# A change to a kernel

A Trainium2 kernel in raw Bass. Each change is traced through the code before it is run; then its result is given, and at the end why.

## The inputs

From the reference program:

~~~python
D_MODEL = 1024
BATCH = 1
SEQ = 512
DEPTH = 1
EXPAND = 2
D_MIX = EXPAND * D_MODEL
HEAD_DIM = 64
D_SSM = D_MIX // 2
D_ATT = D_MIX - D_SSM
H_SSM = D_SSM // HEAD_DIM
H_ATT = D_ATT // HEAD_DIM
SSM_GROUPS = 2
SSM_HPG = H_SSM // SSM_GROUPS
D_STATE = 128
CONV_K = 4
CONV_DIM = D_SSM + 2 * SSM_GROUPS * D_STATE
SSD_CHUNK = 128
DT_MIN = 0.001
DT_MAX = 0.1
ATT_BLOCK = 128
N_EXPERT_GROUPS = 4
EXPERTS_PER_GROUP = 8
N_EXPERTS = N_EXPERT_GROUPS * EXPERTS_PER_GROUP
D_EXPERT = D_MODEL // 4
TOP_K_IN_GROUP = 2
EPS = 1e-6
OFF_Z = 0
OFF_XBC = OFF_Z + D_SSM
OFF_DT = OFF_XBC + CONV_DIM
OFF_Q = OFF_DT + H_SSM
OFF_K = OFF_Q + D_ATT
OFF_V = OFF_K + D_ATT
OFF_F = OFF_V + D_ATT
IN_COLS = OFF_F + H_ATT
kernel_name = "hybrid_ssd_fox_hmoe"
_drawn_inputs = setup_inputs
def setup_inputs(seed: int = 0) -> dict:
    key = jax.random.key(seed)
    ks = jax.random.split(key, 24)
    f32 = jnp.float32
    nrm = lambda k, shp, sc: (jax.random.normal(k, shp, f32) * sc).astype(f32)
    gain = lambda k, shp: 1.0 + 0.05 * jax.random.normal(k, shp, f32)
    dt0 = jnp.exp(jax.random.uniform(ks[5], (DEPTH, H_SSM), f32, np.log(DT_MIN), np.log(DT_MAX)))
    return {
        "x": jax.random.normal(ks[0], (BATCH, SEQ, D_MODEL), f32),
        "norm_mix_w": gain(ks[1], (DEPTH, D_MODEL)),
        "w_in": nrm(ks[2], (DEPTH, D_MODEL, IN_COLS), D_MODEL ** -0.5),
        "conv_w": nrm(ks[3], (DEPTH, CONV_K, CONV_DIM), CONV_K ** -0.5),
        "conv_b": nrm(ks[4], (DEPTH, CONV_DIM), 0.01),
        "dt_bias": dt0 + jnp.log(-jnp.expm1(-dt0)),
        "a_log": jnp.log(jax.random.uniform(ks[6], (DEPTH, H_SSM), f32, 1.0, 16.0)),
        "d_skip": gain(ks[7], (DEPTH, H_SSM)),
        "ssm_norm_w": gain(ks[8], (DEPTH, D_SSM)),
        "q_norm_w": gain(ks[9], (DEPTH, HEAD_DIM)),
        "k_norm_w": gain(ks[10], (DEPTH, HEAD_DIM)),
        "fox_f_bias": 3.0 + 0.5 * jax.random.normal(ks[11], (DEPTH, H_ATT), f32),
        "att_out_norm_w": gain(ks[12], (DEPTH, D_ATT)),
        "w_out": nrm(ks[13], (DEPTH, D_MIX, D_MODEL), D_MIX ** -0.5),
        "norm_ffn_w": gain(ks[14], (DEPTH, D_MODEL)),
        "w_router_group": nrm(ks[15], (DEPTH, D_MODEL, N_EXPERT_GROUPS), D_MODEL ** -0.5),
        "b_router_group": nrm(ks[16], (DEPTH, N_EXPERT_GROUPS), 0.01),
        "w_router_expert": nrm(ks[17], (DEPTH, D_MODEL, N_EXPERTS), D_MODEL ** -0.5),
        "b_router_expert": nrm(ks[18], (DEPTH, N_EXPERTS), 0.01),
        "w_expert_gate": nrm(ks[19], (DEPTH, N_EXPERTS, D_MODEL, D_EXPERT), D_MODEL ** -0.5),
        "w_expert_up": nrm(ks[20], (DEPTH, N_EXPERTS, D_MODEL, D_EXPERT), D_MODEL ** -0.5),
        "w_expert_down": nrm(ks[21], (DEPTH, N_EXPERTS, D_EXPERT, D_MODEL), D_EXPERT ** -0.5),
    }
def setup_inputs(seed=0):
    import zlib
    import numpy as np
    out = dict(_drawn_inputs(seed))
    spreads = {}
    factors = {'conv_b': 4.764, 'b_router_group': 7.827, 'b_router_expert': 6.448}
    for name, (base, spread) in spreads.items():
        noise = np.random.default_rng([zlib.crc32(name.encode()), seed]).standard_normal(out[name].shape)
        drawn = base * np.exp(spread * noise) if base else spread * noise
        out[name] = __import__('jax').numpy.asarray(drawn.astype(out[name].dtype))
    for name, factor in factors.items():
        out[name] = (out[name] * factor).astype(out[name].dtype)
    return out
~~~

## The kernel

This version passes the check below. Parts that the changes do not touch are left out, as marked.

~~~python
from contextlib import ExitStack
import concourse.bass as bass
from concourse import mybir
ALU = mybir.AluOpType
ACT = mybir.ActivationFunctionType
AX = mybir.AxisListType.X
F32 = mybir.dt.float32
F32R = mybir.dt.float32r
BF16 = mybir.dt.bfloat16
I32 = mybir.dt.int32
P = 128
D = 1024
T = 512
TC = T // P
KC = D // P
H = 16
HD = 64
# ... lines 18 to 25 left out
NG, NEG = 4, 8
NE = NG * NEG
DE = 256
# ... lines 29 to 35 left out
RAW = 6
HL = 10
BLOCKS = ([("xbc", 2), ("xbc", 0), ("xbc", 1), ("z", 0), ("z", 1), ("q", 0), ("q", 1), ("k", 0), ("k", 1),
           ("v", 0), ("v", 1), ("so", 0), ("so", 1), ("ao", 0), ("ao", 1)])
NSLOT = len(BLOCKS) * KC
N_XBC, N_Z, N_QK, N_V, N_SO, N_AO, N_END = 0, 12, 20, 36, 44, 52, 60
FEAT = [8, 9, 10, 11, 0, 1, 2, 3, 4, 5, 6, 7]
TRANSPOSED = [n for n in range(12) if FEAT[n] < 10]
T_X, T_QK, T_SY, T_P, T_AY, T_XN, T_END = 8, 18, 34, 42, 106, 114, 122
NU = TC * H
CV_MIX, CV_SSM, CV_ATT, CV_TAP, CV_CB, CV_Q, CV_K, CV_N = 0, 8, 16, 24, 72, 84, 85, 86
def hybrid_layer(nc, x, norm_mix_w, w_in, conv_w, conv_b, dt_bias, a_log, d_skip, ssm_norm_w, q_norm_w, k_norm_w,
# ... lines 48 to 50 left out
    xn_dram = nc.dram_tensor("xn_rows", [T, D], F32).ap()
    slots_dram = nc.dram_tensor("slots", [T * NE, 4], I32).ap()
    slots_by_pos = slots_dram.rearrange("(s e) w -> s (e w)", e=NE)
    with ExitStack() as ctx:
        uid = [0]
        def sb(name, shape, dt=F32, where=ctx):
            return where.enter_context(nc.sbuf_tensor("s_" + name, shape, dt))
        def overlay(name, kbytes, *groups):
            got = {}
            for group in groups:
                with ExitStack() as inner:
                    for n, shape, dt in group:
                        got[n] = sb(n, shape, dt, inner)
            sb(name, [P, kbytes * 256])
            return got
        sems = {}
        def sem(name):
            if name not in sems:
                sems[name] = ctx.enter_context(nc.semaphore(name))
            return sems[name]
# ... lines 71 to 81 stand in the diff
        m.update(overlay("region_s", 51,
                         [("hTl", [P, KC, T], F32R), ("Btm", [P, TC, 256], F32), ("BC", [P, 4, T], F32),
                          ("up", [P, 2, T + 3], F32), ("acc", [P, 2, T], F32), ("xs", [P, 2, T], F32), ("dtfT", [32, T], F32)],
                         [("pad_s", [P, 28 * 256], F32), ("dec", [P, 2, BLK], F32), ("M", [P, 2, BLK], F32), ("Xs", [P, DS], F32),
                          ("Hst", [P, DS], F32), ("y", [P, DS], F32), ("yo", [P, BLK], F32), ("cbs", [P, 256], F32)],
                         [("gu0", [P, 2, 2, KC, DE], F32), ("dn0", [P, 2, 2, D], F32)]))
        m.update(overlay("region_t", 14,
                         [("sq", [P, BLK], F32), ("qn", [P, 2, BLK], F32), ("slot_init", [P, 512], I32),
# ... lines 90 to 100 stand in the diff
        zs = sb("zs", [P, TC, D])
        ident, tri, stri, ones = (sb(n, [P, P]) for n in ("ident", "tri", "stri", "ones"))
        ident_b, mask_ssd, mask_att = (sb(n, [P, P], BF16) for n in ("ident_b", "mask_ssd", "mask_att"))
        hsel = sb("hsel", [96, 32], BF16)
        crow = sb("crow", [96, T], BF16)
        cvec = sb("cvec", [P, CV_N])
        qkw = sb("qkw", [P, 1])
        eps = sb("eps", [P, 1])
        brow = sb("brow", [P, 32])
        alog, dskip = sb("alog", [P, H]), sb("dskip", [P, H])
        rbias = sb("rbias", [P, NG + NE])
        sp, lf, cum, tot = (sb(n, [P, TC, 32]) for n in ("sp", "lf", "cum", "tot"))
        ncum, ecum, dte, etot = (sb(n, [P, TC, H]) for n in ("ncum", "ecum", "dte", "etot"))
        ea = sb("ea", [P, H])
        ssq, rln, rx = (sb(n, [P, 4]) for n in ("ssq", "rln", "rx"))
        yss, yln, rs_s = (sb(n, [P, 4]) for n in ("yss", "yln", "rs_s"))
        ass, aln, rs_a = (sb(n, [P, 4]) for n in ("ass", "aln", "rs_a"))
        fss, fln, rf = (sb(n, [P, 4]) for n in ("fss", "fln", "rf"))
        qss, qr = (sb(n, [P, 16, 8]) for n in ("qss", "qr"))
        nmax, rsum, rinv = (sb(n, [P, NU]) for n in ("nmax", "rsum", "rinv"))
# ... lines 121 to 131 stand in the diff
        most_i = sb("most_i", [P, 1], I32)
        slots = m["slots"]
        slot = m["slot"]
        spare = sb("spare", [1, 1])
        ps = [ctx.enter_context(nc.psum_tensor(f"bank{i}", [P, 512], F32)) for i in range(8)]
        raw, wh, wl = m["raw"], m["wh"], m["wl"]
        xin, hTf, hTh, hTl = m["xin"], m["hTf"], m["hTh"], m["hTl"]
        qT, kT, X, ya = m["qT"], m["kT"], m["X"], m["ya"]
        Btm, BC, up, acc, xs = m["Btm"], m["BC"], m["up"], m["acc"], m["xs"]
        dec, M, Xs, Hst, y, yo, cbs = (m[n] for n in ("dec", "M", "Xs", "Hst", "y", "yo", "cbs"))
        Pe, PT, yTf = m["Pe"], m["PT"], m["yTf"]
# ... lines 143 to 151 stand in the diff
            return ap.unsqueeze(len(ap.shape)).broadcast_to(list(shape))
        def slot_source(i):
            kind, j = BLOCKS[i // KC]
# ... lines 155 to 160 left out
        def pass_read(eng, n):
            if n < N_Z:
                eng.wait_ge(sem("up_copied"), n + 1)
            elif n < N_QK:
                eng.wait_ge(sem("z_silu"), n - N_Z + 1)
            elif n < N_V:
                eng.wait_ge(sem("qk_scaled"), n - N_QK + 1)
            elif n < N_SO:
                eng.wait_ge(sem("v_copied"), n - N_V + 1)
            else:
                eng.wait_ge(sem("residual_added"), n - N_SO + 1)
        def slot_read(eng, i):
            b, k = divmod(i, KC)
            if k < KC - 1:
                eng.wait_ge(sem("slot_used"), b * (KC - 1) + k + 1)
            else:
                eng.wait_ge(sem("pass_done"), 4 * b + 4)
        def low_made(eng, what, i):
            eng.wait_ge(sem(f"{what}_low_{'dve' if i % 2 else 'pool'}"), i // 2 + 1)
        def low_part(eng, what, i, low, full, high):
            eng.wait_ge(sem(what + "_high"), i + 1)
# ... lines 182 to 195 left out
        def t_read(eng, i):
            if i < T_X:
                eng.wait_ge(sem("hT_scaled"), i + 1)
            elif i < T_QK:
                eng.wait_ge(sem("x_rows"), i - T_X + 1)
            elif i < T_SY:
                eng.wait_ge(sem("qkT_stored"), i - T_QK + 1)
            elif i < T_P:
                eng.wait_ge(sem("yT_scaled"), i - T_SY + 1)
            elif i < T_AY:
                pt_stored(eng, i - T_P)
# ... lines 207 to 213 stand in the diff
            return ps[2 + i % 2]
        def load_weight_slot(sp, i):
            if i >= RAW:
                low_made(sp, "w", i - RAW)
            sp.dma_start(raw[:, i % RAW, :], slot_source(i)).then_inc(sem(f"raw_in{i % RAW}"), 16)
# ... lines 219 to 222 left out
        def load_gate_up(sp, p, b, wrap=False):
            e = p % NPAIR if wrap else p
            for half in range(2):
                for which, w in ((0, w_expert_gate), (1, w_expert_up)):
                    src = w[0][bass.ds(e + half * NPAIR, 1)].rearrange("e (k p) f -> p (e k) f", p=P)
                    sp.dma_start(m[f"gu{b}"][:, half, which, :, :], src).then_inc(sem(f"gu_in{b}"), 16)
        def load_down(sp, p, b, wrap=False):
            e = p % NPAIR if wrap else p
            for half in range(2):
                src = w_expert_down[0][bass.ds(e + half * NPAIR, 1)].rearrange("e (k p) n -> p (e k) n", p=P)
                sp.dma_start(m[f"dn{b}"][:, half, :, :], src).then_inc(sem(f"dn_in{b}"), 16)
        def load_experts(sp, p, b, free, wrap=False):
# ... lines 235 to 238 left out
        def experts(eng, expert):
# ... lines 240 to 244 left out
            eng.wait_ge(sem("most_known"), 1)
# ... lines 246 to 252 left out
        def _(sp):
# ... lines 254 to 258 left out
            for i in range(N_AO // 4 * KC):
# ... lines 260 to 262 left out
            sp.dma_start(zs[:, :, :], x.rearrange("(c p) d -> p c d", p=P)).then_inc(sem("residual_in"), 16)
            for i in range(N_AO // 4 * KC, NSLOT):
                load_weight_slot(sp, i)
# ... lines 266 to 281 stand in the diff
                load_experts(sp, it * 2 + 1, 0, it * 2)
                load_experts(sp, it * 2 + 2, 1, it * 2 + 1)
            load_experts(sp, NPAIR - 1, 0, NPAIR - 2)
            sp.wait_ge(sem("most_known"), 1)
# ... lines 286 to 296 left out
        def _(pool):
            count = [0]
            def step():
                count[0] += 1
                return count[0]
            pool.memset(ones[:], 1.0).then_inc(sem("const_ones"), 1)
            pool.memset(ident[:], 0.0).then_inc(sem("pool_seq"), 1)
            pool.wait_ge(sem("pool_seq"), step())
# ... lines 305 to 312 left out
            pool.tensor_copy(ident_b[:], ident[:]).then_inc(sem("pool_seq"), 1)
            pool.wait_ge(sem("pool_seq"), step())
            pool.memset(mask_ssd[:], 0.0).then_inc(sem("pool_seq"), 1)
            pool.wait_ge(sem("pool_seq"), step())
            pool.memset(mask_att[:], 0.0).then_inc(sem("pool_seq"), 1)
            pool.wait_ge(sem("pool_seq"), step())
            pool.affine_select(out=mask_ssd[:], in_=mask_ssd[:], compare_op=ALU.is_ge, fill=MASKED, base=0,
                               pattern=[[1, P]], channel_multiplier=-1).then_inc(sem("pool_seq"), 1)
            pool.wait_ge(sem("pool_seq"), step())
            pool.affine_select(out=mask_att[:], in_=mask_att[:], compare_op=ALU.is_ge, fill=MASKED, base=0,
                               pattern=[[-1, P]], channel_multiplier=1).then_inc(sem("pool_seq"), 1)
            pool.wait_ge(sem("pool_seq"), step())
            pool.memset(hsel[:], 0.0).then_inc(sem("pool_seq"), 1)
            pool.wait_ge(sem("pool_seq"), step())
            for part in range(3):
                last = pool.affine_select(out=hsel[:], in_=hsel[:], compare_op=ALU.not_equal, fill=1.0, base=-32 * part,
                                          pattern=[[-1, 32]], channel_multiplier=1)
                if part < 2:
                    last.then_inc(sem("pool_seq"), 1)
                    pool.wait_ge(sem("pool_seq"), step())
            last.then_inc(sem("const_masks"), 1)
            pool.iota(iota[:], [[1, NE]], base=0, channel_multiplier=0, allow_small_or_imprecise_dtypes=True)\
                .then_inc(sem("pool_seq"), 1)
            pool.wait_ge(sem("pool_seq"), step())
# ... lines 337 to 342 stand in the diff
            pool.memset(init[:].rearrange("p (s w) -> p s w", w=4)[:, :, 1], NO_ROW).then_inc(sem("pool_seq"), 1)
            pool.wait_ge(sem("pool_seq"), step())
            pool.dma_start(slots_dram.rearrange("(p s) w -> p (s w)", p=P), init[:]).then_inc(sem("slots_cleared"), 16)
# ... lines 346 to 360 left out
            def gate(c):
                pool.wait_ge(sem("y_whole"), 2 * c + 2)
                pool.wait_ge(sem("z_silu"), TC + c + 1)
                pool.tensor_tensor(zs[:, c, :], y[:], zs[:, c, :], ALU.mult).then_inc(sem("gated"), 1)
# ... lines 365 to 384 left out
            pool.wait_ge(sem("payload_ready"), 1)
            for k in range(2):
                for c in range(TC):
                    pool.indirect_dma_start(
                        out=slots_dram[:, :], out_offset=bass.IndirectOffsetOnAxis(ap=dest_i[:, k, c:c + 1], axis=0),
                        in_=pay[:, k, c, :], in_offset=None).then_inc(sem("slots_moved"), 16)
            pool.wait_ge(sem("slots_moved"), 16 * (2 * TC))
            pool.wait_ge(sem("xn_out"), 16 * TC)
            def held(n):
                pool.wait_ge(sem("pool_seq"), n + count[0])
                pool.tensor_tensor(spare[0:1, 0:1], ones[0:1, 0:1], ones[0:1, 0:1], ALU.mult).then_inc(sem("pool_seq"), 1)
            def gather(p, r4, n):
# ... lines 397 to 404 left out
                pool.tensor_copy(slot[:, r4, :], slots[:, bass.ds(p, 1), :].rearrange("p a w -> p (a w)"))\
                    .then_inc(sem("pool_seq"), 1)
# ... lines 407 to 410 left out
            def gather_more(p, r4, n, row):
# ... lines 412 to 423 left out
                pool.indirect_dma_start(out=m["xg"][:, j, :], out_offset=None, in_=xn_dram[:, :],
                                        in_offset=bass.IndirectOffsetOnAxis(ap=slot[:, r4, 0:1], axis=0))\
                    .then_inc(sem(f"xg_in{j}"), 16)
            def scatter(p, r4, n):
# ... lines 428 to 431 left out
                pool.wait_ge(sem("y_scaled_dve"), p + 1)
                held(n)
# ... lines 434 to 440 stand in the diff
            pool.wait_ge(sem("slots_moved"), 16 * (2 * TC + 2))
            gather(0, 0, 0)
# ... lines 443 to 453 left out
            pool.wait_ge(sem("most_known"), 1)
# ... lines 455 to 465 left out
        def _(act):
# ... lines 467 to 471 left out
            for r, w in ((CV_Q, q_norm_w), (CV_K, k_norm_w)):
                for half in range(2):
                    act.dma_start(vecs[r:r + 1, half * HD:(half + 1) * HD], w[0:1, :]).then_inc(sem("vec_in"), 16)
# ... lines 475 to 478 left out
            act.dma_start(rbias[:, 0:NG], b_router_group[0].partition_broadcast(P)).then_inc(sem("rbias_in"), 16)
            act.dma_start(rbias[:, NG:], b_router_expert[0].partition_broadcast(P)).then_inc(sem("rbias_in"), 16)
# ... lines 481 to 494 left out
            for k in range(KC):
                act.wait_ge(sem("hT_scaled"), k + 1)
                act.activation(hTh[:, k, :], hTf[:, k, :], ACT.Copy).then_inc(sem("hT_high"), 1)
# ... lines 498 to 524 left out
                act.wait_ge(sem("pass_done"), n + 1)
# ... lines 526 to 538 left out
                act.wait_ge(sem("pass_done"), n + 1)
# ... lines 540 to 543 left out
                act.wait_ge(sem("pass_done"), N_QK + i + 1)
# ... lines 545 to 590 left out
                act.wait_ge(sem("pass_done"), n + 1)
# ... lines 592 to 600 left out
            def y_high(k, group):
                act.wait_ge(sem("yT_scaled"), group * KC + k + 1)
                if k == 0:
                    act.wait_ge(sem("pass_done"), N_SO - 1 if group == 0 else N_AO - 1 + 1)
                hi = (hTh, m["ayTh"])[group]
                act.activation(hi[:, k, :], yTf[:, k % 2, :], ACT.Copy).then_inc(sem("yT_high"), 1)
            for k in range(KC):
                y_high(k, 0)
            for n in range(N_SO, N_AO):
                act.wait_ge(sem("pass_done"), n + 1)
# ... lines 611 to 618 left out
            def pt_store(v):
                n = P * (v // H + 1)
                act.wait_ge(sem("p_transposed"), v + 1)
                if v >= 2:
                    act.wait_ge(sem("pv_done"), v - 1)
                act.activation(PT[:, v % 2, 0:n], tbank(T_P + v)[:, 0:n], ACT.Copy).then_inc(sem("pt_stored_act"), 1)
# ... lines 625 to 631 left out
            for c in range(TC):
# ... lines 633 to 635 left out
                else:
                    act.wait_ge(sem("p_transposed"), NU)
# ... lines 638 to 640 left out
            for k in range(KC):
                if k == 0:
                    act.wait_ge(sem("s_done"), NU)
                y_high(k, 1)
            for n in range(N_AO, N_AO + 4):
                act.wait_ge(sem("pass_done"), n + 1)
                highs_after(n)
            act.preload_act_table_set("natural_log")
            act.dma_start(m["wffn"][:], norm_ffn_w[0].partition_broadcast(P)).then_inc(sem("wffn_in"), 16)
            act.dma_start(wr[:, :, 0:NG], w_router_group[0].rearrange("(k p) g -> p k g", p=P)).then_inc(sem("wr_in"), 16)
            act.dma_start(wr[:, :, NG:], w_router_expert[0].rearrange("(k p) g -> p k g", p=P)).then_inc(sem("wr_in"), 16)
            for c in range(TC):
                act.wait_ge(sem("residual_added"), 12 + c + 1)
                if c:
                    act.wait_ge(sem("f_squared"), c)
                act.activation(m["xnT"][:, 0:2, :].rearrange("p k t -> p (k t)"), zs[:, c, :], ACT.Square, accum_out=fss[:, c:c + 1]).then_inc(sem("f_squared"), 1)
            act.wait_ge(sem("f_squared"), TC)
# ... lines 658 to 667 stand in the diff
            act.activation(e2, e2, ACT.Exp).then_inc(sem("pair_exp"), 1)
            def expert(p, r4, first=False):
                j = r4 % 2
# ... lines 671 to 673 left out
                act.activation(m["xgT"][:, j, 0:4, :].rearrange("p k t -> p (k t)"), ps[2][:], ACT.Copy).then_inc(sem("xgT_act"), 1)
# ... lines 675 to 677 left out
                act.activation(m["sg"][:], ps[j][:, 0:DE], ACT.Silu).then_inc(sem("gate_silu"), 1)
# ... lines 679 to 685 left out
        def _(pe):
            pe.wait_ge(sem("const_ident"), 1)
            pe.wait_ge(sem("vec_in"), 16 * 9)
            pe.transpose(ps[7][:, 0:CV_N], vecs[:], ident[0:CV_N, 0:CV_N]).then_inc(sem("cvec_done"), 1)
# ... lines 690 to 705 left out
            def one_pass(n):
# ... lines 707 to 710 left out
                if n in (N_AO, N_AO + 1):
                    pe.wait_ge(sem("ya_stored"), 6 + n - N_AO + 1)
# ... lines 713 to 732 left out
                last.then_inc(sem("pass_done"), 1)
# ... lines 734 to 747 left out
            def small_cums():
# ... lines 749 to 751 left out
                flat = lf[:].rearrange("p c h -> p (c h)")
# ... lines 753 to 891 left out
            def pv(v):
# ... lines 893 to 905 left out
                last.then_inc(sem("pv_done"), 1)
            pe.wait_ge(sem("v_copied"), 8)
            pe.wait_ge(sem("qkT_stored"), 16)
            for v in range(NU + 3):
                if v < NU:
                    scores(v)
                if 1 <= v <= NU:
# ... lines 913 to 915 left out
            pe.wait_ge(sem("ya_stored"), 8)
            for k in range(KC):
# ... lines 918 to 942 stand in the diff
                if not first or j:
                    pe.wait_ge(sem("xgT_act"), p)
                    pe.wait_ge(sem("xgT_dve"), p)
                for k in range(KC):
                    last = pe.transpose(ps[2 + k // 4][:, (k % 4) * P:(k % 4 + 1) * P], m["xg"][:, j, k * P:(k + 1) * P], ident[:])
# ... lines 948 to 982 left out
        def _(dve):
            count = [0]
            def step():
                count[0] += 1
                return count[0]
            dve.memset(eps[:], EPS).then_inc(sem("eps_set"), 1)
            dve.wait_ge(sem("eps_set"), 1)
            dve.memset(up[:, :, 0:3], 0.0).then_inc(sem("dve_seq"), 1)
            dve.wait_ge(sem("dve_seq"), step())
# ... lines 992 to 994 left out
            dve.scalar_tensor_tensor(out=qkw[:], in0=cvec[:, CV_Q:CV_Q + 1], scalar=HD ** -0.5, in1=cvec[:, CV_K:CV_K + 1],
                                     op0=ALU.mult, op1=ALU.mult).then_inc(sem("qkw_known"), 1)
# ... lines 997 to 1014 left out
                .then_inc(sem("dve_seq"), 1)
            dve.wait_ge(sem("dve_seq"), step())
            dve.tensor_scalar(u[:, :, H:], u[:, :, H:], -1.0, None, ALU.mult).then_inc(sem("dve_seq"), 1)
            dve.wait_ge(sem("dve_seq"), step())
# ... lines 1019 to 1024 left out
            dve.reciprocal(rw[:], w1[:]).then_inc(sem("dve_seq"), 1)
            dve.wait_ge(sem("dve_seq"), step())
            dve.scalar_tensor_tensor(out=cor[:], in0=w1[:], scalar=-1.0, in1=ew[:], op0=ALU.add, op1=ALU.subtract)\
                .then_inc(sem("dve_seq"), 1)
            dve.wait_ge(sem("dve_seq"), step())
            dve.tensor_tensor(cor[:], cor[:], rw[:], ALU.mult).then_inc(sem("dve_seq"), 1)
            dve.wait_ge(sem("dve_seq"), step())
            dve.wait_ge(sem("dt_ln"), 1)
            dve.tensor_tensor(sp[:], ab[:], cor[:], ALU.subtract).then_inc(sem("dve_seq"), 1)
            dve.wait_ge(sem("dve_seq"), step())
            dve.scalar_tensor_tensor(out=sp[:], in0=u[:], scalar=0.0, in1=sp[:], op0=ALU.max, op1=ALU.add)\
                .then_inc(sem("dve_seq"), 1)
            dve.wait_ge(sem("dve_seq"), step())
# ... lines 1038 to 1040 left out
                .then_inc(sem("dve_seq"), 1)
            dve.wait_ge(sem("dve_seq"), step())
# ... lines 1043 to 1045 left out
            dve.tensor_copy(cum[:], ps[7][:, 0:P].rearrange("p (c h) -> p c h", c=TC)).then_inc(sem("dve_seq"), 1)
            dve.wait_ge(sem("dve_seq"), step())
            dve.tensor_copy(tot[:], ps[7][:, P:2 * P].rearrange("p (c h) -> p c h", c=TC)).then_inc(sem("dve_seq"), 1)
            dve.wait_ge(sem("dve_seq"), step())
            for c in range(TC - 1):
                dve.tensor_tensor(cum[:, c + 1:, H:], cum[:, c + 1:, H:],
                                  tot[:, c:c + 1, H:].broadcast_to([P, TC - 1 - c, H]), ALU.add).then_inc(sem("dve_seq"), 1)
                dve.wait_ge(sem("dve_seq"), step())
            dve.tensor_scalar(cum[:, :, H:], cum[:, :, H:], -1.0, None, ALU.mult).then_inc(sem("dve_seq"), 1)
            dve.wait_ge(sem("dve_seq"), step())
            dve.tensor_scalar(ncum[:], cum[:, :, 0:H], -1.0, None, ALU.mult).then_inc(sem("dve_seq"), 1)
            dve.wait_ge(sem("dve_seq"), step())
            dve.tensor_tensor(res[:, :, 0:H], tot[:, :, 0:H], cum[:, :, 0:H], ALU.subtract).then_inc(sem("ends_known"), 1)
            dve.wait_ge(sem("ends_known"), 1)
            dve.tensor_copy(cb3[:, :, 0:32], cum[:]).then_inc(sem("dve_seq"), 1)
            dve.wait_ge(sem("dve_seq"), step())
            dve.tensor_tensor(u[:], cum[:], cb3[:, :, 0:32], ALU.subtract).then_inc(sem("dve_seq"), 1)
            dve.wait_ge(sem("dve_seq"), step())
            dve.tensor_copy(cb3[:, :, 32:64], u[:]).then_inc(sem("dve_seq"), 1)
            dve.wait_ge(sem("dve_seq"), step())
            dve.tensor_tensor(u[:], u[:], cb3[:, :, 32:64], ALU.subtract).then_inc(sem("dve_seq"), 1)
            dve.wait_ge(sem("dve_seq"), step())
# ... lines 1068 to 1084 left out
                    .then_inc(sem("dve_seq"), 1)
                dve.wait_ge(sem("dve_seq"), step())
# ... lines 1087 to 1089 left out
                        ins.then_inc(sem("dve_seq"), 1)
                        dve.wait_ge(sem("dve_seq"), step())
# ... lines 1092 to 1151 left out
                        .then_inc(sem("dve_seq"), 1)
                    dve.wait_ge(sem("dve_seq"), step())
# ... lines 1154 to 1186 left out
            def add_residual(i):
                n = N_SO + i
                dve.wait_ge(sem("pass_done"), n + 1)
# ... lines 1190 to 1205 left out
            def row_max(v):
                n = P * (v // H + 1)
                dve.wait_ge(sem("s_done"), v + 1)
                dve.tensor_reduce(nmax[:, v:v + 1], ps[4 + v % 3][:, 0:n], AX, ALU.max, negate=True).then_inc(sem("max_known"), 1)
            def pt_store(v):
                n = P * (v // H + 1)
                dve.wait_ge(sem("p_transposed"), v + 1)
                if v >= 2:
                    dve.wait_ge(sem("pv_done"), v - 1)
                dve.tensor_copy(PT[:, v % 2, 0:n], tbank(T_P + v)[:, 0:n]).then_inc(sem("pt_stored_dve"), 1)
            def ya_store(w):
                qb, g = divmod(w, 2)
                dve.wait_ge(sem("pv_done"), 8 * w + 8)
                dve.reciprocal(rinv[:, 8 * w:8 * w + 8], rsum[:, 8 * w:8 * w + 8]).then_inc(sem("dve_seq"), 1)
                dve.wait_ge(sem("dve_seq"), step())
                if w == 0:
                    dve.wait_ge(sem("pass_done"), N_AO)
                dve.tensor_tensor(heads(ya[:, qb, g * BLK:(g + 1) * BLK]), heads(ps[w % 2][:]), over(rinv[:, 8 * w:8 * w + 8], P, 8, HD),
                                  ALU.mult).then_inc(sem("ya_stored"), 1)
# ... lines 1225 to 1234 left out
            for i in range(8, 16):
                add_residual(i)
            dve.wait_ge(sem("f_rstd"), 1)
# ... lines 1238 to 1247 stand in the diff
                              rbias[:].unsqueeze(1).broadcast_to([P, TC, 36]), ALU.add).then_inc(sem("dve_seq"), 1)
            dve.wait_ge(sem("dve_seq"), step())
            def first_max(vals, top, at, tmp, n):
                dve.tensor_reduce(top, vals, AX, ALU.max).then_inc(sem("dve_seq"), 1)
                dve.wait_ge(sem("dve_seq"), step())
                dve.tensor_tensor(tmp, vals, over(top, P, TC, n), ALU.is_lt).then_inc(sem("dve_seq"), 1)
                dve.wait_ge(sem("dve_seq"), step())
                dve.scalar_tensor_tensor(out=tmp, in0=tmp, scalar=float(NE), in1=iota[:, 0:n].unsqueeze(1).broadcast_to([P, TC, n]),
                                         op0=ALU.mult, op1=ALU.add).then_inc(sem("dve_seq"), 1)
                dve.wait_ge(sem("dve_seq"), step())
                dve.tensor_reduce(at, tmp, AX, ALU.min).then_inc(sem("dve_seq"), 1)
                dve.wait_ge(sem("dve_seq"), step())
            def one_hot(dst, at, n):
                dve.tensor_tensor(dst, iota[:, 0:n].unsqueeze(1).broadcast_to([P, TC, n]), over(at, P, TC, n), ALU.is_equal)\
                    .then_inc(sem("dve_seq"), 1)
                dve.wait_ge(sem("dve_seq"), step())
            groups = lg[:, :, 0:NG]
            first_max(groups, gm, gi, goh[:], NG)
# ... lines 1266 to 1280 stand in the diff
            dve.scalar_tensor_tensor(out=sel2[:], in0=oh[:], scalar=MASKED, in1=sel[:], op0=ALU.mult, op1=ALU.add)\
                .then_inc(sem("dve_seq"), 1)
# ... lines 1283 to 1351 stand in the diff
                if not first:
                    dve.wait_ge(sem("gate_up_done"), p - 1)
                dve.tensor_copy(m["xgT"][:, j, 4:8, :].rearrange("p k t -> p (k t)"), ps[3][:]).then_inc(sem("xgT_dve"), 1)
# ... lines 1355 to 1357 left out
                dve.tensor_tensor(m["hid"][:], m["sg"][:], ps[j][:, DE:], ALU.mult).then_inc(sem("hid_done"), 1)
# ... lines 1359 to 1361 left out
                dve.tensor_copy(m["hidT"][:, j, :], ps[4][:, 0:DE]).then_inc(sem("hidT_stored"), 1)
# ... lines 1363 to 1386 left out
~~~

## The check

Each version is built for the chip and then run in the instruction-level simulator with its race detector on. The run must end, and the outputs must be finite and agree with the reference within bounds. A version can fail by a data race, a semaphore race, a deadlock, NaN or inf, wrong values, a read of memory that it has not written, or a refusal by the build. The simulator fills memory that was never written with NaN and refuses most reads of bytes that still belong to an earlier tile.

## Change 1, to the kernel above

~~~diff
--- before.py
+++ after.py
@@ -71,11 +71,12 @@
         m = {}
         m.update(overlay("region_w", 52,
                          [("raw", [P, RAW, BLK], F32), ("wh", [P, HL, BLK], F32R), ("wl", [P, HL, BLK], F32R)],
-                         [("gu1", [P, 2, 2, KC, DE], F32), ("dn1", [P, 2, 2, D], F32)]))
+                         [("dn1", [P, 2, 2, D], F32), ("gu1", [P, 2, 2, KC, DE], F32)]))
         m.update(overlay("region_qk", 48,
                          [("xin", [P, TC, D], F32), ("hTf", [P, KC, T], F32)],
                          [("qT", [P, KC, T], F32), ("kT", [P, KC, T], F32), ("X", [P, TC, D], F32)],
                          [("ayTh", [P, KC, T], F32R), ("ayTl", [P, KC, T], F32R)],
+                         [("xn", [P, TC, D], F32)],
                          [("gu2", [P, 2, 2, KC, DE], F32), ("dn2", [P, 2, 2, D], F32)]))
         m.update(overlay("region_h", 16, [("hTh", [P, KC, T], F32R)], [("ya", [P, TC, D], F32)], [("xnT", [P, KC, T], F32)],
                          [("xg", [P, 2, D], F32), ("xgT", [P, 2, KC, P], F32)]))
@@ -90,11 +91,10 @@
                           ("wdtf", [P, KC, 32], F32), ("cb3", [P, TC, 96], BF16), ("vecs", [CV_N, P], F32)]
                          + [(n, [P, TC, 32], F32) for n in ("u", "ab", "ew", "w1", "rw", "cor", "res")],
                          [("Pe", [P, 3, T], F32), ("PT", [P, 2, T], F32), ("yTf", [P, 2, T], F32)],
-                         [("wffn", [P, D], F32), ("lgT", [NG + NE, T], F32), ("wr", [P, KC, NG + NE], F32), ("lg", [P, TC, NG + NE], F32),
-                          ("gsel", [P, TC, NG, NEG], F32),
-                          ("cnt", [P, NE], F32)]
+                         [("wffn", [P, D], F32), ("lgT", [P, T // 2], F32), ("wr", [P, KC, NG + NE], F32), ("lg", [P, TC, NG + NE], F32),
+                          ("gsel", [P, TC, NG, NEG], F32), ("E12", [P, 2, TC, NE], F32), ("t12", [P, 2, TC, NE], F32)]
                          + [(n, [P, TC, NEG], F32) for n in ("sel", "sel2", "oh", "t8")]
-                         + [(n, [P, TC, NE], F32) for n in ("E1", "E2", "occ", "rank", "t32", "occ_tot")],
+                         + [(n, [P, TC, NE], F32) for n in ("occ",)],
                          [("sg", [P, DE], F32), ("hid", [P, DE], F32), ("hidT", [P, 2, DE], F32), ("yrow", [P, 2, D], F32),
                           ("slots", [P, NPAIR, 4], I32), ("slot", [P, 4, 4], I32)],
                          ))
@@ -121,11 +121,11 @@
         iota = sb("iota", [P, NE])
         tok = sb("tok", [P, TC])
         lgT, wr = m["lgT"], m["wr"]
-        per_token = sb("per_token", [P, 13, TC])
-        r4a, r4b, gi, gm, zg, pg, m1, i1, m2, i2, e2, g1, g2 = (per_token[:, i, :] for i in range(13))
+        per_token = sb("per_token", [P, 11, TC])
+        inv, gi, gm, zg, pg, m1, i1, m2, i2, e2, e21 = (per_token[:, i, :] for i in range(11))
         goh, gex = sb("goh", [P, TC, NG]), sb("gex", [P, TC, NG])
         eid = sb("eid", [P, 2, TC])
-        dest = sb("dest", [P, 2, TC])
+        place = sb("place", [P, 2, TC])
         dest_i = sb("dest_i", [P, 2, TC], I32)
         pay = sb("pay", [P, 2, TC, 4], I32)
         most = sb("most", [P, 1])
@@ -143,9 +143,8 @@
         V = X
         wdtf, cb3, vecs, u, ab, ew, w1, rw, cor, res = (
             m[n] for n in ("wdtf", "cb3", "vecs", "u", "ab", "ew", "w1", "rw", "cor", "res"))
-        cnt = m["cnt"]
         lg, gsel, sel, sel2, oh, t8 = (m[n] for n in ("lg", "gsel", "sel", "sel2", "oh", "t8"))
-        E1, E2, occ, rank, t32, occ_tot = (m[n] for n in ("E1", "E2", "occ", "rank", "t32", "occ_tot"))
+        E12, t12, occ, xn = (m[n] for n in ("E12", "t12", "occ", "xn"))
         def heads(ap, n=HD):
             return ap.rearrange("p (h d) -> p h d", d=n)
         def over(ap, *shape):
@@ -207,7 +206,9 @@
             elif i < T_XN:
                 eng.wait_ge(sem("yT_scaled"), KC + i - T_AY + 1)
             else:
-                eng.wait_ge(sem("xnT_stored"), i - T_XN + 1)
+                xnT_stored(eng, i - T_XN)
+        def xnT_stored(eng, k):
+            eng.wait_ge(sem("xnT_stored_act" if k % 2 == 0 else "xnT_stored_dve"), k // 2 + 1)
         def pt_stored(eng, v):
             eng.wait_ge(sem("pt_stored_act" if v % 2 == 0 else "pt_stored_dve"), v // 2 + 1)
         def tbank(i):
@@ -266,16 +267,20 @@
             sp.wait_ge(sem("pass_done"), N_AO)
             load_gate_up(sp, 0, 0)
             load_down(sp, 0, 0)
+            sp.wait_ge(sem("pv_done"), NU)
+            load_down(sp, 2, 2)
+            sp.wait_ge(sem("pass_done"), N_AO + 4)
+            for i in range(NSLOT - RAW, NSLOT):
+                low_made(sp, "w", i)
+            load_down(sp, 1, 1)
             sp.wait_ge(sem("pass_done"), N_END)
+            load_gate_up(sp, 1, 1)
             for c in range(TC):
                 sp.wait_ge(sem("residual_added"), 12 + c + 1)
                 sp.dma_start(out[c * P:(c + 1) * P, :], zs[:, c, :]).then_inc(sem("out_stored"), 16)
-            load_gate_up(sp, 1, 1)
-            load_down(sp, 1, 1)
-            load_gate_up(sp, 2, 2)
             sp.wait_ge(sem("xn_transposed"), KC)
             sp.wait_ge(sem("xn_out"), 16 * TC)
-            load_down(sp, 2, 2)
+            load_gate_up(sp, 2, 2)
             load_experts(sp, 3, 0, 1)
             load_experts(sp, 4, 1, 2)
             with sp.Fori(2, NPAIR // 2 - 1) as it:
@@ -337,6 +342,11 @@
             pool.iota(tok[:], [[P, TC]], base=0, channel_multiplier=1, allow_small_or_imprecise_dtypes=True)\
                 .then_inc(sem("pool_seq"), 1)
             pool.wait_ge(sem("pool_seq"), step())
+            for field in (0, 1, 3):
+                for k in range(2):
+                    pool.tensor_copy(pay[:, k, :, field], tok[:]).then_inc(sem("tokens_known" if field == 3 and k else "pool_seq"), 1)
+                    if field < 3 or k == 0:
+                        pool.wait_ge(sem("pool_seq"), step())
             init = m["slot_init"]
             pool.memset(init[:], 0).then_inc(sem("pool_seq"), 1)
             pool.wait_ge(sem("pool_seq"), step())
@@ -434,7 +444,7 @@
                 pool.indirect_dma_start(out=out[:, :], out_offset=bass.IndirectOffsetOnAxis(ap=slot[:, r4, 1:2], axis=0),
                                         in_=m["yrow"][:, j, :], in_offset=None, bounds_check=T - 1, oob_is_err=False,
                                         compute_op=ALU.add).then_inc(sem(f"rows_out{j}"), 16)
-            pool.wait_ge(sem("router_read"), 1)
+            pool.wait_ge(sem("most_known"), 1)
             for half in range(2):
                 pool.dma_start(slots[half * CAP:(half + 1) * CAP, :, :].rearrange("p e w -> p (e w)"),
                                slots_by_pos[0:CAP, half * NPAIR * 4:(half + 1) * NPAIR * 4]).then_inc(sem("slots_moved"), 16)
@@ -658,10 +668,12 @@
             rstd(fss[:], fln[:], rf[:], "f", 1, D)
             for c in range(TC):
                 act.wait_ge(sem("xn_scaled"), c + 1)
-                act.dma_start(xn_dram[c * P:(c + 1) * P, :], X[:, c, :]).then_inc(sem("xn_out"), 16)
-            for k in range(KC):
+                act.dma_start(xn_dram[c * P:(c + 1) * P, :], xn[:, c, :]).then_inc(sem("xn_out"), 16)
+            for k in range(0, KC, 2):
                 act.wait_ge(sem("xn_transposed"), k + 1)
-                act.activation(m["xnT"][:, k, :], tbank(T_XN + k)[:], ACT.Copy).then_inc(sem("xnT_stored"), 1)
+                act.activation(m["xnT"][:, k, :], tbank(T_XN + k)[:], ACT.Copy).then_inc(sem("xnT_stored_act"), 1)
+            act.wait_ge(sem("router_done"), 1)
+            act.activation(lgT[HD:HD + NG + NE, :], ps[4][HD:HD + NG + NE, 0:T // 2], ACT.Copy).then_inc(sem("logits_copied"), 1)
             act.wait_ge(sem("group_shifted"), 1)
             act.activation(gex[:], gex[:], ACT.Exp).then_inc(sem("group_exp"), 1)
             act.wait_ge(sem("pair_diff"), 1)
@@ -918,25 +930,38 @@
                 y_transpose(k, 1)
             for n in range(N_AO, N_END):
                 one_pass(n)
-            for k in range(KC):
-                t_read(pe, T_XN + k - 2)
-                for c in range(TC):
-                    pe.wait_ge(sem("xn_scaled"), c + 1)
-                    last = pe.transpose(tbank(T_XN + k)[:, c * P:(c + 1) * P], X[:, c, k * P:(k + 1) * P], ident[:])
-                last.then_inc(sem("xn_transposed"), 1)
+            def router(k):
+                xnT_stored(pe, k)
+                for half in range(2):
+                    last = pe.matmul(ps[4][half * HD:half * HD + NG + NE, 0:T // 2], wr[:, k, :],
+                                     m["xnT"][:, k, half * T // 2:(half + 1) * T // 2], start=(k == 0), stop=(k == KC - 1))
+                return last
             pe.wait_ge(sem("wr_in"), 16 * 2)
-            for k in range(KC):
-                pe.wait_ge(sem("xnT_stored"), k + 1)
-                last = pe.matmul(ps[4][0:NG + NE, :], wr[:, k, :], m["xnT"][:, k, :], start=(k == 0), stop=(k == KC - 1))
+            for k in range(KC + 2):
+                if k < KC:
+                    t_read(pe, T_XN + k - 2)
+                    for c in range(TC):
+                        pe.wait_ge(sem("xn_scaled"), c + 1)
+                        last = pe.transpose(tbank(T_XN + k)[:, c * P:(c + 1) * P], xn[:, c, k * P:(k + 1) * P], ident[:])
+                    last.then_inc(sem("xn_transposed"), 1)
+                if k >= 2:
+                    last = router(k - 2)
             last.then_inc(sem("router_done"), 1)
-            pe.wait_ge(sem("logits_copied"), 1)
+            pe.wait_ge(sem("logits_copied"), 2)
             for c in range(TC):
-                last = pe.transpose(ps[5][:, c * 36:(c + 1) * 36], lgT[:, c * P:(c + 1) * P], ident[0:36, 0:36])
+                r = slice(c // 2 * HD, c // 2 * HD + NG + NE)
+                last = pe.transpose(ps[5][:, c * 36:(c + 1) * 36], lgT[r, c % 2 * P:(c % 2 + 1) * P], ident[r, r])
             last.then_inc(sem("router_rows"), 1)
             pe.wait_ge(sem("occupied"), 1)
             flat = occ[:].rearrange("p c e -> p (c e)")
-            pe.matmul(ps[7][:, 0:P], stri[:], flat, start=True, stop=True)
-            pe.matmul(ps[7][:, P:2 * P], ones[:], flat, start=True, stop=True).then_inc(sem("ranks_done"), 1)
+            last = pe.matmul(ps[7][:, 0:P], stri[:], flat, start=True, stop=False)
+            for c in range(1, TC):
+                last = pe.matmul(ps[7][:, c * NE:P], ones[:], flat[:, 0:P - c * NE], start=False, stop=(c == TC - 1),
+                                 skip_group_check=True)
+            last.then_inc(sem("ranks_done"), 1)
+            for c in range(TC):
+                last = pe.matmul(ps[6][:, 0:NE], ones[:], occ[:, c, :], start=(c == 0), stop=(c == TC - 1))
+            last.then_inc(sem("ranks_done"), 1)
             def expert(p, r4, first=False):
                 j = r4 % 2
                 pe.wait_ge(sem(f"xg_in{j}"), (p - j) * 8 + 16)
@@ -1238,10 +1263,13 @@
             dve.wait_ge(sem("wffn_in"), 16)
             dve.wait_ge(sem("residual_added"), 16)
             for c in range(TC):
-                dve.scalar_tensor_tensor(out=X[:, c, :], in0=zs[:, c, :], scalar=rf[:, c:c + 1], in1=m["wffn"][:], op0=ALU.mult,
+                dve.scalar_tensor_tensor(out=xn[:, c, :], in0=zs[:, c, :], scalar=rf[:, c:c + 1], in1=m["wffn"][:], op0=ALU.mult,
                                          op1=ALU.mult).then_inc(sem("xn_scaled"), 1)
+            for k in range(1, KC, 2):
+                dve.wait_ge(sem("xn_transposed"), k + 1)
+                dve.tensor_copy(m["xnT"][:, k, :], tbank(T_XN + k)[:]).then_inc(sem("xnT_stored_dve"), 1)
             dve.wait_ge(sem("router_done"), 1)
-            dve.tensor_copy(lgT[:], ps[4][0:NG + NE, :]).then_inc(sem("logits_copied"), 1)
+            dve.tensor_copy(lgT[0:NG + NE, :], ps[4][0:NG + NE, 0:T // 2]).then_inc(sem("logits_copied"), 1)
             dve.wait_ge(sem("router_rows"), 1)
             dve.wait_ge(sem("rbias_in"), 16 * 2)
             dve.tensor_tensor(lg[:], ps[5][:, 0:TC * 36].rearrange("p (c e) -> p c e", c=TC),
@@ -1266,15 +1294,10 @@
             dve.tensor_tensor(gex[:], groups, over(gm, P, TC, NG), ALU.subtract).then_inc(sem("group_shifted"), 1)
             dve.wait_ge(sem("group_shifted"), 1)
             one_hot(goh[:], gi, NG)
-            for g in range(NG):
-                dve.tensor_tensor(gsel[:, :, g, :], lg[:, :, NG + g * NEG:NG + (g + 1) * NEG],
-                                  goh[:, :, g:g + 1].broadcast_to([P, TC, NEG]), ALU.mult).then_inc(sem("dve_seq"), 1)
-                dve.wait_ge(sem("dve_seq"), step())
-            dve.tensor_tensor(gsel[:, :, 0, :], gsel[:, :, 0, :], gsel[:, :, 1, :], ALU.add).then_inc(sem("dve_seq"), 1)
-            dve.wait_ge(sem("dve_seq"), step())
-            dve.tensor_tensor(gsel[:, :, 2, :], gsel[:, :, 2, :], gsel[:, :, 3, :], ALU.add).then_inc(sem("dve_seq"), 1)
-            dve.wait_ge(sem("dve_seq"), step())
-            dve.tensor_tensor(sel[:], gsel[:, :, 0, :], gsel[:, :, 2, :], ALU.add).then_inc(sem("dve_seq"), 1)
+            dve.tensor_tensor(gsel[:], lg[:, :, NG:].rearrange("p c (g e) -> p c g e", g=NG), over(goh[:], P, TC, NG, NEG), ALU.mult)\
+                .then_inc(sem("dve_seq"), 1)
+            dve.wait_ge(sem("dve_seq"), step())
+            dve.tensor_reduce(sel[:], gsel[:].rearrange("p c g e -> p c e g"), AX, ALU.add).then_inc(sem("dve_seq"), 1)
             dve.wait_ge(sem("dve_seq"), step())
             first_max(sel[:], m1, i1, t8[:], NEG)
             one_hot(oh[:], i1, NEG)
@@ -1283,69 +1306,44 @@
             dve.wait_ge(sem("dve_seq"), step())
             first_max(sel2[:], m2, i2, t8[:], NEG)
             dve.tensor_tensor(e2, m2, m1, ALU.subtract).then_inc(sem("pair_diff"), 1)
-            dve.wait_ge(sem("pair_diff"), 1)
             for k, at in ((0, i1), (1, i2)):
                 dve.scalar_tensor_tensor(out=eid[:, k, :], in0=gi, scalar=float(NEG), in1=at, op0=ALU.mult, op1=ALU.add)\
                     .then_inc(sem("dve_seq"), 1)
-                dve.wait_ge(sem("dve_seq"), step())
-            one_hot(E1[:], eid[:, 0, :], NE)
-            one_hot(E2[:], eid[:, 1, :], NE)
-            dve.tensor_tensor(occ[:], E1[:], E2[:], ALU.add).then_inc(sem("occupied"), 1)
-            dve.wait_ge(sem("occupied"), 1)
+                last = step()
+            dve.wait_ge(sem("dve_seq"), last)
+            dve.tensor_tensor(E12[:].rearrange("p k c e -> p (k c) e"), iota[:].unsqueeze(1).broadcast_to([P, 2 * TC, NE]),
+                              over(eid[:].rearrange("p k c -> p (k c)"), P, 2 * TC, NE), ALU.is_equal).then_inc(sem("dve_seq"), 1)
+            dve.wait_ge(sem("dve_seq"), step())
+            dve.tensor_tensor(occ[:], E12[:, 0], E12[:, 1], ALU.add).then_inc(sem("occupied"), 1)
             dve.wait_ge(sem("group_exp"), 1)
             dve.tensor_reduce(zg, gex[:], AX, ALU.add).then_inc(sem("dve_seq"), 1)
             dve.wait_ge(sem("dve_seq"), step())
             dve.reciprocal(pg, zg).then_inc(sem("dve_seq"), 1)
-            dve.wait_ge(sem("dve_seq"), step())
             dve.wait_ge(sem("pair_exp"), 1)
-            dve.tensor_scalar(g2, e2, 1.0, None, ALU.add).then_inc(sem("dve_seq"), 1)
-            dve.wait_ge(sem("dve_seq"), step())
-            dve.reciprocal(r4a, g2).then_inc(sem("dve_seq"), 1)
-            dve.wait_ge(sem("dve_seq"), step())
-            dve.tensor_tensor(g1, r4a, pg, ALU.mult).then_inc(sem("dve_seq"), 1)
-            dve.wait_ge(sem("dve_seq"), step())
-            dve.tensor_tensor(g2, e2, g1, ALU.mult).then_inc(sem("dve_seq"), 1)
+            dve.tensor_scalar(e21, e2, 1.0, None, ALU.add).then_inc(sem("dve_seq"), 1)
+            step()
+            dve.wait_ge(sem("dve_seq"), step())
+            dve.reciprocal(inv, e21).then_inc(sem("dve_seq"), 1)
+            dve.wait_ge(sem("dve_seq"), step())
+            gates = pay[:, :, :, 2].bitcast(F32)
+            dve.wait_ge(sem("tokens_known"), 1)
+            dve.tensor_tensor(gates[:, 0, :], inv, pg, ALU.mult).then_inc(sem("dve_seq"), 1)
+            dve.wait_ge(sem("dve_seq"), step())
+            dve.tensor_tensor(gates[:, 1, :], e2, gates[:, 0, :], ALU.mult).then_inc(sem("dve_seq"), 1)
             dve.wait_ge(sem("dve_seq"), step())
             dve.wait_ge(sem("ranks_done"), 1)
-            dve.tensor_copy(rank[:], ps[7][:, 0:P].rearrange("p (c e) -> p c e", c=TC)).then_inc(sem("dve_seq"), 1)
-            dve.wait_ge(sem("dve_seq"), step())
-            dve.tensor_copy(occ_tot[:], ps[7][:, P:2 * P].rearrange("p (c e) -> p c e", c=TC)).then_inc(sem("dve_seq"), 1)
-            dve.wait_ge(sem("dve_seq"), step())
-            for c in range(TC - 1):
-                dve.tensor_tensor(rank[:, c + 1:, :], rank[:, c + 1:, :], occ_tot[:, c:c + 1, :].broadcast_to([P, TC - 1 - c, NE]),
-                                  ALU.add).then_inc(sem("dve_seq"), 1)
-                dve.wait_ge(sem("dve_seq"), step())
-            dve.tensor_tensor(cnt[:], occ_tot[:, 0, :], occ_tot[:, 1, :], ALU.add).then_inc(sem("dve_seq"), 1)
-            dve.wait_ge(sem("dve_seq"), step())
-            dve.tensor_tensor(cnt[:], cnt[:], occ_tot[:, 2, :], ALU.add).then_inc(sem("dve_seq"), 1)
-            dve.wait_ge(sem("dve_seq"), step())
-            dve.tensor_tensor(cnt[:], cnt[:], occ_tot[:, 3, :], ALU.add).then_inc(sem("dve_seq"), 1)
-            dve.wait_ge(sem("dve_seq"), step())
-            dve.tensor_reduce(most[:], cnt[:], AX, ALU.max).then_inc(sem("dve_seq"), 1)
-            dve.wait_ge(sem("dve_seq"), step())
+            dve.tensor_tensor(t12[:], E12[:], ps[7][:, 0:P].rearrange("p (c e) -> p c e", c=TC).unsqueeze(1)
+                              .broadcast_to([P, 2, TC, NE]), ALU.mult).then_inc(sem("dve_seq"), 1)
+            dve.wait_ge(sem("dve_seq"), step())
+            dve.tensor_reduce(place[:], t12[:], AX, ALU.add).then_inc(sem("dve_seq"), 1)
+            dve.wait_ge(sem("dve_seq"), step())
+            dve.scalar_tensor_tensor(out=dest_i[:], in0=place[:], scalar=float(NE), in1=eid[:], op0=ALU.mult, op1=ALU.add)\
+                .then_inc(sem("payload_ready"), 1)
+            dve.wait_ge(sem("ranks_done"), 2)
+            dve.tensor_reduce(most[:], ps[6][:, 0:NE], AX, ALU.max).then_inc(sem("dve_seq"), 1)
+            dve.wait_ge(sem("dve_seq"), step())
+            dve.wait_ge(sem("payload_ready"), 1)
             dve.tensor_copy(most_i[:], most[:]).then_inc(sem("most_known"), 1)
-            for k, E, g in ((0, E1, g1), (1, E2, g2)):
-                dve.tensor_tensor(t32[:], E[:], rank[:], ALU.mult).then_inc(sem("dve_seq"), 1)
-                dve.wait_ge(sem("dve_seq"), step())
-                dve.tensor_reduce(r4b, t32[:], AX, ALU.add).then_inc(sem("dve_seq"), 1)
-                dve.wait_ge(sem("dve_seq"), step())
-                dve.scalar_tensor_tensor(out=dest[:, k, :], in0=r4b, scalar=float(NE), in1=eid[:, k, :], op0=ALU.mult, op1=ALU.add)\
-                    .then_inc(sem("dve_seq"), 1)
-                dve.wait_ge(sem("dve_seq"), step())
-                dve.tensor_copy(dest_i[:, k, :], dest[:, k, :]).then_inc(sem("dve_seq"), 1)
-                dve.wait_ge(sem("dve_seq"), step())
-                dve.tensor_copy(pay[:, k, :, 0], tok[:]).then_inc(sem("dve_seq"), 1)
-                dve.wait_ge(sem("dve_seq"), step())
-                dve.tensor_copy(pay[:, k, :, 1], tok[:]).then_inc(sem("dve_seq"), 1)
-                dve.wait_ge(sem("dve_seq"), step())
-                dve.tensor_copy(pay[:, k, :, 2].bitcast(F32), g).then_inc(sem("dve_seq"), 1)
-                dve.wait_ge(sem("dve_seq"), step())
-                dve.tensor_copy(pay[:, k, :, 3], tok[:]).then_inc(sem("dve_seq"), 1)
-                dve.wait_ge(sem("dve_seq"), step())
-            dve.tensor_copy(r4a, r4b).then_inc(sem("payload_ready"), 1)
-            dve.wait_ge(sem("payload_ready"), 1)
-            dve.wait_ge(sem("xnT_stored"), KC)
-            dve.tensor_copy(r4a, r4b).then_inc(sem("router_read"), 1)
             def expert(p, r4, first=False):
                 j = r4 % 2
                 dve.wait_ge(sem("xg_transposed"), p + 1)
~~~

### Trace

1. The hunks, in order.
- region_w: `dn1` moves ahead of `gu1`.
- region_qk: `xn` [P,TC,D] is a new group.
- region_t: `lgT` becomes [P,256]; `E12` and `t12` are added; `E1`, `E2`, `rank`, `t32`, `occ_tot` and `cnt` go.
- `per_token` has 11 rows, and `place` replaces `dest`.
- `xnT_stored` splits into `_act` and `_dve`.
- sp: the order and waits of the `dn2`, `dn1`, `gu1` and `gu2` loads change.
- Pool: fills `pay` fields 0, 1, 3 early (`tokens_known`), and waits on `most_known` in place of `router_read`.
- ACT: even `xnT` copies, and half of `lgT`.
- PE: interleaved router in two partition ranges of bank 4, transposes into bank 5, ranks in bank 7, counts in bank 6.
- DVE: odd `xnT` copies, batched selection, gates written straight into `pay`, `dest_i` written directly.

2. region_w. With BLK = 512, raw is 0-12 KiB, wh 12-32, wl 32-52. `dn1` is 2*2*1024*4 = 16 KiB at 0-16, so it covers raw and wh slots 0 and 1. `gu1` is at 16-48. Can the early `load_down(sp, 1, 1)` hit live weights? NSLOT = 120. The last users of wh slots 0 and 1 are i = 110 and 111, in block 13 (slots 104-111), which is passes 52-55. The wait is `pass_done` >= N_AO + 4 = 56, so PE is finished with them. For raw, `low_made` is awaited for i = 114..119, up to 60 on each of the two low semaphores. A low follows its `w_high`, so the ACT reads precede it too. `load_gate_up(sp, 1, 1)` comes after `pass_done` N_END. Closed.

3. region_qk. qT is 0-16 KiB, kT 16-32, X 32-48; `xn` is 0-16, `gu2` 0-32, `dn2` 32-48. `load_down(sp, 2, 2)` overwrites X, which is V. `sp.wait_ge(sem("pv_done"), NU)` follows all 64 pv reads, and `xn` no longer lives in X. DVE writes `xn` over ayTh after `residual_added` 16, hence after all 60 passes, the last eight of which read ayTh. `load_gate_up(sp, 2, 2)` waits for `xn_transposed` 8 and `xn_out` 64, the two readers of `xn`; the ayTl readers ended at N_END. Can sp block others? All 120 slot loads are issued before these waits, and neither pv nor the passes need a later sp load. Closed.

4. region_t bytes for the router group: 4096 + 1024 + 1152 + 576 + 512 + 1024 + 1024 + 512 + 512 = 10432 of 14336. It is smaller than before. wr now starts at 5120, over Pe (0-6144) and PT (6144-10240). ACT issues that load after `pass_done` N_AO+4, when every pv has ended. The expert group puts slots at 12288, beyond the router bytes. yTf underneath was read before the AO passes ended.

5. Pool fill. Six copies: five increment `pool_seq`, each with a `step()` wait, and (field 3, k 1) increments `tokens_known` with no step. Five increments, five steps. The scatter reads `pay` after `payload_ready`, which DVE raises after waiting on `tokens_known` and on both gate writes. tok is awaited first. Nothing on Pool touches PSUM. Closed.

6. xnT and router. T_XN = 114, so k = 0 uses bank 2 and k = 1 bank 3. ACT drains bank 2 at `xn_transposed` 1, 3, 5, 7; DVE drains bank 3 at 2, 4, 6, 8.
- PE k = 0, 1: `t_read(112)` and `t_read(113)` take the yT branch.
- k = 2: waits `xnT_stored_act` 1, transposes 2, then router(0).
- k = 5: waits `xnT_stored_dve` 2, transposes, then router(3).
- k = 9: router(7), which carries `router_done`.

No wait needs a later item. ACT's Square scratch covers xnT[:,0:2]; DVE's write of k = 1 comes after `f_rstd`, which follows `f_squared` TC. Closed.

7. Bank 4. Half 0 writes partitions 0:36 and half 1 64:100, columns 0:256. Does half 1's `start` destroy half 0? The Trainium skill (PSUM) states that the clear covers the bank on the quadrants written: 0-1 against 2-3. They are independent, and start partition 64 with 36 columns is a legal column tile. wr is read for all 128 rows, after `wr_in` 32.

8. The logits copies: DVE reads 0:36 and ACT 64:100 of bank 4, perhaps at once. The same PSUM page gives different quadrants of one bank as clean. `logits_copied` >= 2 needs both increments, of which there are exactly two. Rows 36:64 of lgT stay unwritten, but PE reads only 0:36 and 64:100.

9. The transposes into bank 5. c = 0, 1 use rows 0:36; c = 2, 3 use rows 64:100 with `ident[r, r]`, a true identity block. Operand partitions match and the output columns are c*36. Do different row tiles collide in one bank? c = 1 and c = 2 have no wait between them, and the Trainium skill's PSUM page warns that two TensorE writes from different row tiles into one bank and quadrant can raise a collision. Both write all four quadrants of ps[5]. They sit on one in-order queue, so values and memory order are right. The hazard holds for concurrent tiles of one tiling mode; whether K = 36 at row 0 runs as a row tile, and whether the check models it, is not shown. It stays an open risk.

10. Ranks. The first matmul covers ps[7] columns 0:128 with `start=True`. Then c = 1 adds flat[:,0:96] into 32:128, c = 2 flat[:,0:64] into 64:128, c = 3 flat[:,0:32] into 96:128. Chunk 3 gains the totals of chunks 2, 1, 0, and chunk 1 that of chunk 0: the old carry. The bits are set over 0:128, so these accumulate. Counts go to bank 6, so DVE reading bank 7 at `ranks_done` 1 does not meet them. Bank 6's score readers ended long before.

11. DVE selection. gsel's operands need at most three free dims: [4,4,8] with lg strides 36, 8, 1, and goh broadcast. The reduce over g gives sel [P,4,8]; exactly one group is nonzero. The two eid writes are followed by one wait on the second count, which covers both. E12 is [P,8,32] in k, c order, matching eid.

12. The unwaited ops. `reciprocal(pg, zg)` adds one; then e21 adds one; the bare `step()` plus the next makes the wait cover both. e2 is read only after `pair_exp`, and ACT rewrites it after `pair_diff`. inv*pg is g1 and e2*g1 is g2, the old formulas. t12 takes one PSUM input. `place*32 + eid` is an exact small integer converted to int32. `most` reads bank 6 after `ranks_done` 2. `most_known` follows `payload_ready`.

13. The dropped `router_read`. xg overlays xnT; its gather follows `most_known`, DVE having waited `router_done`, which follows every xnT store and read. ACT's lgT copy is covered by `logits_copied` and then `router_rows`. For the first expert, banks 2 and 3 were last read by stores 6 and 7, which router(6) and router(7) waited for.

14. Weighing: no certain fault was found. The riskiest new access is the early dn1 load over raw and wh, closed by `pass_done` N_AO+4 with the `low_made` loop. The remaining doubt is step 9's row tiles in bank 5, and after it the builder's group bookkeeping around `skip_group_check`. The forecast is a pass.

Verdict before the run: it passes the check (chance of passing: 74 in 100).

### Result

The version failed with a data race.

~~~text
PsumBankConflict: PSUM bank conflict (core 0): PE WRITE(bank5) and the earlier PE WRITE(bank5) both use PSUM bank 5, partitions 0-31, and nothing orders them: the earlier instruction is PE instruction #2433 and engine PE is only synchronized with PE instructions through #2431. PSUM collision: two Tensor Engine matmuls from different row tiles (stationary operands at SBUF partitions 0 and 64, tiling mode 64x128) write the same PSUM bank quadrant (partitions 0-127 and 0-127) without ordering. The PE array runs different row tiles of one tiling mode concurrently; on trn2 this is NRT error 1004 (PSUM_COLLISION) at 4 or more fp32 columns per matmul and silently wrong sums at 1-2 columns.
Prior Instruction I-5687 :  PE Matmult out=[dt.float32@bank5_set+36:[[512, 128], [1, 36]]] in=[dt.float32@s_ident_set:[[128, 36], [1, 36]], dt.float32@s_lgT_set+128:[[256, 36], [1, 128]]] start_tensor_calc=True stop_tensor_calc=True is_transpose=True tile_size=(64, 128) tile_position=(0, 0) 
Current Instruction I-5688 :  PE Matmult out=[dt.float32@bank5_set+72:[[512, 128], [1, 36]]] in=[dt.float32@s_ident_set+8256:[[128, 36], [1, 36]], dt.float32@s_lgT_set+16384:[[256, 36], [1, 128]]] start_tensor_calc=True stop_tensor_calc=True is_transpose=True tile_size=(64, 128) tile_position=(64, 0) 
~~~

## Trying a fix

Step 9 found it: I-5687 is c = 1, `lgT` partition 0, columns 36:72; I-5688 is c = 2, partition 64, columns 72:108. Both write bank 5 in tiling mode 64x128. PE must wait for c = 1 to complete before it issues c = 2.

~~~diff
--- before.py
+++ after.py
@@ -952,4 +952,7 @@
                 r = slice(c // 2 * HD, c // 2 * HD + NG + NE)
                 last = pe.transpose(ps[5][:, c * 36:(c + 1) * 36], lgT[r, c % 2 * P:(c % 2 + 1) * P], ident[r, r])
+                if c == 1:
+                    last.then_inc(sem("router_rows_low"), 1)
+                    pe.wait_ge(sem("router_rows_low"), 1)
             last.then_inc(sem("router_rows"), 1)
             pe.wait_ge(sem("occupied"), 1)
~~~

The increment rides on transpose c = 1, and c = 0 completes before it in order, so both are finished before row tile 64 starts. `router_rows` keeps its count of 1, and the new wait needs only PE's own work, so no deadlock arises. One more semaphore is needed. The doubt left is a fault behind this one, in the ranks accumulation with `skip_group_check` or the batched DVE selection, neither of which the message shows to have been reached. Chance of passing: 77 in 100.

The patched version stopped with an error in the simulator.

~~~text
RuntimeError: Attempt to read from psum tensor bank7 but that data is in the middle of an accumulation group. 
~~~

### A second try, on top of the first

The bank 5 conflict is gone, and a second fault that it hid now shows. The message says that bank7 is read in the middle of an accumulation group; it names neither reader nor columns. The change's first ranks matmul, `stri` into `ps[7][:, 0:P]`, has `start=True, stop=False`. The `ones` matmuls then cover 32:128, 64:128 and 96:128, all with `skip_group_check=True`, and only c = 3 has `stop`, which did not close the group. The read is DVE's multiply into `t12` over `ps[7][:, 0:P]` after `ranks_done` 1. A repair must leave no column open when it is read. One complete group per 32-column chunk does so: `stri` on its own chunk, `ones` on each earlier chunk, `stop` on the last. It needs no skipped check.

~~~diff
--- before.py
+++ after.py
@@ -957,9 +957,8 @@
             last.then_inc(sem("router_rows"), 1)
             pe.wait_ge(sem("occupied"), 1)
-            flat = occ[:].rearrange("p c e -> p (c e)")
-            last = pe.matmul(ps[7][:, 0:P], stri[:], flat, start=True, stop=False)
-            for c in range(1, TC):
-                last = pe.matmul(ps[7][:, c * NE:P], ones[:], flat[:, 0:P - c * NE], start=False, stop=(c == TC - 1),
-                                 skip_group_check=True)
+            for c in range(TC):
+                last = pe.matmul(ps[7][:, c * NE:(c + 1) * NE], stri[:], occ[:, c, :], start=True, stop=(c == 0))
+                for b in range(c):
+                    last = pe.matmul(ps[7][:, c * NE:(c + 1) * NE], ones[:], occ[:, b, :], start=False, stop=(b == c - 1))
             last.then_inc(sem("ranks_done"), 1)
             for c in range(TC):
~~~

Chunk c gets one `stri` term and c `ones` terms, ten matmuls in all, with the same sums as before. Each group ends before the next `start`, which clears bits of finished columns but not their data. All use 128 partitions of stationary operand, so no row tiles arise. `ranks_done` still rides on the last one. The bank 6 counts are one closed group. What remains is a fault in the DVE steps after the bank 7 read, or in the later expert loads. Chance of passing: 82 in 100.

The patched version passed the check.

The pass bears out both hunks (not run on a chip). The wait orders the bank 5 row tiles, and the closed groups leave bank 7 readable with the same sums, so the patch clears both messages. Only the first is a fault that a chip would meet; the second hunk meets a rule of the simulator. It gives up overlap between `c` = 1 and 2, and the wide rank matmuls: four become ten. The first cause's "PE must wait" is too strong: separate banks would also keep the row tiles apart.

## Why change 1 failed

The deciding rule is in the first message and in the Trainium skill (PSUM): different row tiles of one tiling mode may not write one bank × quadrant at once, even in disjoint columns, and software must order them. A chip would be harmed too: more than 4 fp32 columns are written, which gives error 1004 (not run on a chip). Before change 1 all four transposes read `lgT[:, c * P:(c + 1) * P]` from partition 0, so only one row tile was in use.

The second run gives another rule, one of the simulator: it refuses a read of PSUM data whose accumulation group is still open. On the chip the flag that ends a group has no observable effect, by the same page, so the sums there would not have suffered. Before the change each of the two ranks matmuls into bank 7 had both `start=True` and `stop=True`.

The trace in hindsight. Step 9 reached the exact pair and quoted the rule, then left it as "an open risk". It said "whether K = 36 at row 0 runs as a row tile" is not shown, and step 14 forecast a pass over it. The Trainium skill (TensorE) takes the row tile position from where the operands start in SBUF. `lgT[r, ...]` and `ident[r, r]` start at 0 and 64, and 36 rows do not fill the array, so two row tiles were derivable; the exact size (64, 128) comes from the message.

Step 9's "one in-order queue, so values and memory order are right" is also wrong: the PSUM page requires synchronization between row tiles, and queue order does not replace it.

Step 14's second doubt, the bookkeeping around `skip_group_check`, proved founded, though the trouble came at the read in the simulator and not as a refusal by the build. Step 10 checked that the bits accumulate and did not ask whether the final `stop` closes the group. The patched version ends a group on every chunk.

To carry over. When a change splits a TensorE operand over partition ranges such as 0:36 and 64:100, derive each instruction's row tile from its SBUF start partition and check that different row tiles of one tiling mode, with no wait or explicit drain between them, do not write the same PSUM bank and quadrants, even in disjoint columns. When it accumulates over column ranges that differ, check also, for the simulator, that each column's group is closed before it is read.
